# A change to a kernel

A Trainium2 kernel in Tile. Each change is traced through the code before it is run; then its result is given, and at the end why.

## The inputs

From the reference program:

~~~python
D_MODEL = 1024
BATCH = 1
SEQ = 512
DEPTH = 2
GRID_W = 64
CTX_LEN = 256
HEAD_DIM = 128
ROPE_THETA = 10000.0
EPS = 1e-6
NEG_INF = -1e30
RET_HEADS = 4
RET_DK = HEAD_DIM
RET_DV = HEAD_DIM
RET_WIDTH = RET_HEADS * RET_DV
RET_CHUNK = 128
ATT_Q_HEADS = 4
ATT_KV_HEADS = 2
ATT_GROUP = ATT_Q_HEADS // ATT_KV_HEADS
ATT_WIDTH = ATT_Q_HEADS * HEAD_DIM
ATT_KV_WIDTH = ATT_KV_HEADS * HEAD_DIM
WINDOW = 128
ATT_BLOCK = 128
EVEN_SPLITS = (RET_WIDTH, 2 * RET_WIDTH, 3 * RET_WIDTH, 4 * RET_WIDTH, 4 * RET_WIDTH + ATT_WIDTH, 4 * RET_WIDTH + ATT_WIDTH + ATT_KV_WIDTH)
EVEN_IN = 4 * RET_WIDTH + ATT_WIDTH + 2 * ATT_KV_WIDTH
EVEN_OUT = RET_WIDTH + ATT_WIDTH
HG_DK = 128
HG_HEADS = D_MODEL // HG_DK
HG_DV = D_MODEL // HG_HEADS
HG_FWIDTH = HG_HEADS * HG_DK
HG_VWIDTH = HG_HEADS * HG_DV
HG_CHUNK = 16
ODD_SPLITS = (HG_FWIDTH, 2 * HG_FWIDTH, 3 * HG_FWIDTH, 3 * HG_FWIDTH + HG_VWIDTH)
ODD_IN = 3 * HG_FWIDTH + 2 * HG_VWIDTH
MOE_GROUPS = 4
MOE_TOP_K = 2
~~~

The reference program's inputs, by name, type and shape:

~~~text
x: float32 [1, 512, 1024]
c: float32 [1, 1024]
ctx: float32 [1, 256, 1024]
c_ctx: float32 [1024]
ada_w: float32 [2, 1024, 6144]
ada_b: float32 [2, 6144]
norm_w: float32 [2, 2, 1024]
final_norm_w: float32 [1024]
ev_w_in: float32 [1, 1024, 3072]
ev_w_out: float32 [1, 1024, 1024]
ret_decay_raw: float32 [1, 2, 4]
att_sink: float32 [1, 4]
od_w_in: float32 [1, 1024, 5120]
od_w_out: float32 [1, 1024, 1024]
hg_lb_logits: float32 [2, 1024]
hg_norm_w: float32 [1, 128]
moe_wg: float32 [2, 1024, 4]
moe_bg: float32 [2, 4]
moe_we: float32 [2, 4, 1024, 8]
moe_be: float32 [2, 4, 8]
moe_w1: float32 [2, 32, 1024, 512]
moe_w3: float32 [2, 32, 1024, 512]
moe_w2: float32 [2, 32, 512, 1024]
~~~

## The kernel

This version passes the check below. Parts that the changes do not touch are left out, as marked.

~~~python
import math
from contextlib import ExitStack
import numpy as np
import concourse.bass as bass
import concourse.tile as tile
from concourse import mybir
F32 = mybir.dt.float32
F16 = mybir.dt.float16
BF = mybir.dt.bfloat16
I32 = mybir.dt.int32
AF = mybir.ActivationFunctionType
ALU = mybir.AluOpType
AX = mybir.AxisListType
PSUM = bass.MemoryType.PSUM
DRAM = bass.MemoryType.DRAM
D = 1024
NCTX = 256
NX = 512
NT = 768
SCALE = 128 ** -0.5
EPS = 1e-6
NE = 32
CAP = 96
NOV = 16
NCOL = NE + NOV
BIG = 1.0e6
WS = 2.0 ** 10
HS = 2.0 ** 5
YS = (2.0 ** 4, 2.0 ** 2)
UN = 1.0 / (WS * HS)
QS = 2.0 ** 4
PS = 2.0 ** 10
CONST_COLS = {}
def const_arrays():
    out = {}
    def put(group, name, a):
        a = np.asarray(a, np.float32)
        parts = out.setdefault(group, [])
        CONST_COLS[name] = (group, sum(p.shape[1] for p in parts), a.shape[1])
        parts.append(a)
    p = np.arange(128)
    rows = lambda a: np.tile(np.asarray(a)[None, :], (128, 1))
# ... lines 43 to 51 left out
    col = np.tile(np.arange(64, dtype=np.float32), 8)
# ... lines 53 to 68 left out
CONSTS = const_arrays()
class Kern:
    def __init__(s, ctx, tc, A):
        s.tc, s.nc, s.A, s.ctx = tc, tc.nc, A, ctx
        s.dbg = {k[4:]: v for k, v in A.items() if k.startswith("dbg_")}
        s.tog = 0
    def dump(s, name, view_out, tile_ap):
        if name in s.dbg:
            s.nc.gpsimd.dma_start(view_out(s.dbg[name]), tile_ap)
    def copy(s, out, in_, scale=None):
        s.tog ^= 1
        if s.tog:
            s.nc.scalar.activation(out, in_, AF.Copy, scale=1.0 if scale is None else scale)
        elif scale is None:
            s.nc.vector.tensor_copy(out, in_)
        else:
            s.nc.vector.tensor_scalar(out, in_, scale, None, op0=ALU.mult)
    def pool(s, name, bufs=1, side=None, psum=False):
        kw = dict(space=PSUM) if psum else {}
        return s.tc.tile_pool(name=name, bufs=bufs, side=side, reuse_waits="tile", **kw)
    def wtile(s, name):
        s.wn += 1
        r = s.rings[s.wn % len(s.rings)]
        return r.tile([128, 2048], F32, tag="w", name=name)
# ... lines 93 to 105 left out
    def wsplit(s, views, shape, pool, name="ws", raw=None, v=None, late=False):
# ... lines 107 to 109 left out
        hi = pool.tile([128, 2048], F16, tag=name + "h", name=name + "h").rearrange("p (a b) -> p a b", a=a)
        lo = pool.tile([128, 2048], F16, tag=name + "l", name=name + "l").rearrange("p (a b) -> p a b", a=a)
# ... lines 112 to 118 left out
    def mm(s, ps, lhsT, rhs, first, last):
        return s.nc.tensor.matmul(ps, lhsT, rhs, start=first, stop=last)
    def pace(s, ins, after, wait=True):
        cl = mybir.DependencyClass.Sync if wait else mybir.DependencyClass.NoSync
        s.tc.add_manual_dep(ins.ins, after.ins.name, mybir.DependencyInfo(cl, mybir.DependencyReason.DATA), reason="pace")
    def mm3(s, ps, L, R, f, first, last):
        fl, fr = f
        s.mm(ps, fl(L[0]), fr(R[0]), first, False)
        s.mm(ps, fl(L[0]), fr(R[1]), False, False)
        return s.mm(ps, fl(L[1]), fr(R[0]), False, last)
    def build(s):
        nc, tc, A, ctx = s.nc, s.tc, s.A, s.ctx
        s.const = ctx.enter_context(s.pool("const"))
        s.rings = [ctx.enter_context(s.pool("ring", bufs=4, side="right"))]
        s.wn = 0
        s.dram = ctx.enter_context(tc.tile_pool(name="dram", bufs=1, space=DRAM))
        s.small = ctx.enter_context(s.pool("small", bufs=3))
        s.xres = s.dram.tile([NT, D], F32, name="xres")
        s.xmid = [s.dram.tile([NT, D], F32, name=f"xmid{i}") for i in range(2)]
        s.h2d = [s.dram.tile([NT, D], F32, name=f"h2d{i}") for i in range(2)]
        s.yd = [s.dram.tile([2 * NT, D], F32, name=f"yd{i}") for i in range(2)]
        s.modd = [[s.dram.tile([8, 512], F32, name=f"modd{l}_{g}") for g in range(3)] for l in range(2)]
# ... lines 141 to 147 left out
    def cload(s, group, pool, q):
        n = CONSTS[group].shape[1]
        t = pool.tile([128, n], F32, name="c" + group)
        q.dma_start(t, s.A[group])
        for k, (g, o, w) in CONST_COLS.items():
            if g == group:
                s.C[k] = t[:, o:o + w]
    def consts(s, ps):
# ... lines 156 to 158 left out
        s.mhalf = s.const.tile([128, 8], F32, name="mhalf")
        nc.gpsimd.memset(s.mhalf, -0.5)
        rows = s.adap.tile([128, 128], F32, name="vrows")
# ... lines 162 to 170 left out
        s.vfm = s.const.tile([128, 128], F32, name="vfm")
        t = ps.tile([128, 512], F32, tag="g", name="vps")
        nc.tensor.transpose(t[:, :128], rows, s.ident)
        nc.vector.tensor_copy(s.vfm, t[:, :128])
        s.cT = s.adap.tile([128, 8, 2, 16], F32, name="cT")
        sc = s.adap.tile([128, 16], F32, name="silc")
# ... lines 177 to 180 left out
    def ada(s, l, g, ps):
        nc, A = s.nc, s.A
        def rows(dst, src, n):
            for j in range(n):
                nc.gpsimd.dma_start(dst[32 * j:32 * j + 32], src[:, j * 512:(j + 1) * 512].to_broadcast([32, 512]))
        ab = s.adap.tile([128, 512], F32, name="adab")
        rows(ab, A["ada_b"][l:l + 1, 2048 * g:2048 * g + 2048], 4)
        if g == 2:
            nb = s.adap.tile([128, 512], F32, name="adan")
            rows(nb, A["norm_w"][l, 1:2], 2)
        pt = ps.tile([128, 512], F32, tag="a", name="adaps")
# ... lines 192 to 197 left out
        m = s.adap.tile([128, 512], F32, name="modr")
        nc.vector.tensor_tensor(m, pt, ab, op=ALU.add)
        if g == 0:
            t = ps.tile([128, 512], F32, tag="a", name="modt")
            for cb in range(4):
                nc.tensor.transpose(t[:, cb * 128:(cb + 1) * 128], m[:, cb * 128:(cb + 1) * 128], s.ident)
            fm = s.const.tile([128, 2, 2, 8], F32, name=f"modfm{l}")
            tv = t.rearrange("p (cb part j r) -> p part j cb r", cb=4, part=2, j=2)
            nw = s.small.tile([128, 8], F32, name="nwh", bufs=1)
# ... lines 207 to 214 left out
        else:
# ... lines 216 to 218 left out
            t = ps.tile([128, 512], F32, tag="a", name="modt")
# ... lines 220 to 222 left out
            s.modr[l][g] = s.const.tile([128, 2 - l, 8], F32, name=f"modr{l}{g}")
# ... lines 224 to 226 left out
    def ada_half(s, hf, ps):
        nc, A = s.nc, s.A
        ab = s.adap.tile([128, 512], F32, tag=("adab", "adan")[hf], name="adah")
# ... lines 230 to 233 left out
        pt = ps.tile([128, 512], F32, tag="a", name="adaps")
# ... lines 235 to 244 left out
        m = s.adap.tile([128, 512], F32, tag="modr", name="modh")
        nc.vector.tensor_tensor(m, pt, ab, op=ALU.add)
        t = ps.tile([128, 512], F32, tag="a", name="modt")
        for cb in range(4):
            s.ada_end = nc.tensor.transpose(t[:, cb * 128:(cb + 1) * 128], m[:, cb * 128:(cb + 1) * 128], s.ident)
        if hf == 0:
            s.modfm[0] = s.const.tile([128, 2, 2, 8], F32, name="modfm0")
            s.nwh = s.small.tile([128, 8], F32, name="nwh", bufs=1)
# ... lines 253 to 255 left out
        u = s.small.tile([128, 2, 4, 2], F32, name="adau", bufs=2)
# ... lines 257 to 263 left out
    def ada_steps(s, ps, groups):
        for l, g in groups:
            yield from s.ada(l, g, ps)
    def mod_bc(s, l, part, st, pool, tag, q=None):
        t = pool.tile([128, D], F32, tag=tag, name=tag, bufs=1)
        g, pp = divmod(part, 2)
        src = s.modd[l][g].rearrange("(j st) n -> st j n", st=2)[st:st + 1, 2 * pp:2 * pp + 2]
        (q or s.nc.gpsimd).dma_start(t.rearrange("p (j n) -> p j n", j=2), src.to_broadcast([128, 2, 512]))
        return t
    def rstd(s, xt, junk, eng=None):
        nc = s.nc
        ss = s.small.tile([128, 1], F32, name="ss", bufs=4)
        nc.scalar.activation(junk, xt, AF.Square, accum_out=ss)
        v = s.small.tile([128, 1], F32, name="vv", bufs=4)
        (eng or nc.vector).tensor_scalar(v, ss, 1.0 / D, EPS, op0=ALU.mult, op1=ALU.add)
        r = s.small.tile([128, 1], F32, name="rr", bufs=4)
        nc.gpsimd.tensor_tensor(r, v, s.mhalf[:, 0:1], op=ALU.pow)
        return r
    def transpose8(s, dst, src, ps, tag):
        for hf in range(2):
            t = ps.tile([128, 512], F32, tag=tag, name="tp")
            for c in range(4):
                k = hf * 4 + c
                s.nc.tensor.transpose(t[:, c * 128:(c + 1) * 128], src[:, k * 128:(k + 1) * 128], s.ident)
            s.copy(dst(hf), t.rearrange("p (c n) -> p c n", c=4))
    def modulate(s, l, xn, hT, ks):
        nc = s.nc
        fm = s.modfm[l]
        for st, c0, c1 in ((0, NCTX, NT), (1, 0, NCTX)):
            for k in ks:
                sc, sh = fm[:, 1, st, k:k + 1], fm[:, 0, st, k:k + 1]
                nc.scalar.activation(hT[0][:, k, c0:c1], xn[:, k, c0:c1], AF.Identity, scale=sc, bias=sh)
                nc.vector.tensor_scalar(xn[:, k, c0:c1], xn[:, k, c0:c1], sc, sh, op0=ALU.mult, op1=ALU.add)
                nc.vector.tensor_tensor(hT[1][:, k, c0:c1], xn[:, k, c0:c1], hT[0][:, k, c0:c1], op=ALU.subtract)
    def halves(s, pool, shape, name, bufs=1):
        return [pool.tile(shape, F16, tag=name + x, name=name + x, bufs=bufs) for x in "hl"]
    def split_to(s, dst, src, scale):
        s.nc.scalar.activation(dst[0], src, AF.Copy, scale=scale)
        s.nc.vector.scalar_tensor_tensor(dst[1], src, scale, dst[0], op0=ALU.mult, op1=ALU.subtract)
    def proj_fm(s, ps, w, c0, hT, t0, t1):
        p = ps.tile([128, 512], F32, tag="g", name="px")[:, :t1 - t0]
        for k in range(8):
            s.mm3(p, w, hT, (lambda a: a[:, k, c0:c0 + 128], lambda a: a[:, k, t0:t1]), k == 0, k == 7)
        return p
    def proj_tm(s, ps, hT, t, ws, n):
        p = ps.tile([128, 512], F32, tag="g", name="pv")[:, :n]
        m = 8 // len(ws)
        for k in range(8):
            s.mm3(p, hT, ws[k // m], (lambda a: a[:, k, t * 128:(t + 1) * 128], lambda a: a[:, k % m]), k == 0, k == 7)
        return p
    def even(s):
        nc, tc, A = s.nc, s.tc, s.A
        with ExitStack() as es:
            pa = es.enter_context(s.pool("ev"))
            mid, es2 = ExitStack(), ExitStack()
            psp = es.enter_context(s.pool("evps", psum=True))
            class PS:
                def tile(_, shape, dt, tag, name):
                    return psp.tile(shape, dt, tag=tag, name=name, bufs={"g": 2, "s": 3, "t": 1, "o": 1, "a": 1}[tag])
# ... lines 323 to 326 left out
            proj = ExitStack()
            pwo = es2.enter_context(s.pool("evwo", side="right"))
            hT = s.halves(proj.enter_context(s.pool("evH", side="right")), [128, 8, NT], "hT")
            pw = mid.enter_context(s.pool("evwt", bufs=2))
            stage = ExitStack()
            st_ = stage.enter_context(s.pool("evstage", bufs=2))
            xnT = st_.tile([128, 8, NT], F32, name="xnT", bufs=1)
# ... lines 334 to 338 left out
            def x_tile(i, t):
                xt = st_.tile([128, D], F32, name="xt", bufs=5)
                nc.sync.dma_start(xt, s.src_rows(0, t))
                r = s.rstd(xt, junk[:, i * D:(i + 1) * D])
                nc.vector.tensor_scalar(xt, xt, r, None, op0=ALU.mult)
                s.transpose8(lambda hf: xnT[:, hf * 4:hf * 4 + 4, t * 128:(t + 1) * 128], xt, ps, "s")
# ... lines 345 to 360 left out
            sink = s.const.tile([128, 2, 4], F32, name="sink")
            nc.sync.dma_start(sink[:, 0], A["att_sink"].to_broadcast([128, 4]))
            lg = s.const.tile([128, 8], F32, name="lg")
# ... lines 364 to 367 left out
            def rope(dst, px):
                rot = wk.tile([128, 512], F32, name="rot")
                for q in range(4):
                    o = q ^ 1
                    nc.scalar.activation(rot[32 * q:32 * q + 32], px[32 * o:32 * o + 32], AF.Copy)
                nc.vector.tensor_tensor(rot, rot, s.C["ropes"], op=ALU.mult)
                t1 = wk.tile([128, 512], F32, name="t1")
                nc.vector.tensor_tensor(t1, px, s.C["ropec"], op=ALU.mult)
                nc.vector.tensor_tensor(t1, t1, rot, op=ALU.add)
                s.split_to(dst, t1, 1.0)
            def roped(w, c0, dst):
                rope([x[:, NCTX:] for x in dst], s.proj_fm(ps, w, c0, hT, NCTX, NT))
                s.split_to([x[:, :NCTX] for x in dst], s.proj_fm(ps, w, c0, hT, 0, NCTX), UN * QS)
# ... lines 381 to 398 left out
            lgx = s.const.tile([128, 3, 4], F32, name="lgx")
# ... lines 400 to 402 left out
            dl = ph.tile([128, 896], F32, name="dl")
# ... lines 404 to 410 left out
            for h in range(4):
# ... lines 412 to 422 left out
                gt = wk.tile([128, 1280], F32, tag="gt", name="gt")
# ... lines 424 to 428 left out
                if h == 3:
                    proj.close()
                    pool = es2.enter_context(s.pool("evwo2", side="right"))
                    wo[0][0] = s.wsplit(None, [4, 512], pool, "wo00", v=s.wo_load(wov, 0, 0))
                    raws = [s.wo_load(wov, a, 1) for a in range(2)]
                    def last():
                        wo[1] = [s.wsplit(None, [4, 512], pool, f"wo{a}1", v=raws[a], late=True) for a in range(2)]
# ... lines 436 to 440 left out
    def attend(s, g, b, aq, ak, av, y, sink, wk, ps):
# ... lines 442 to 444 left out
        mx = s.small.tile([128, 2, 2], F32, name="amx")
        sb = wk.tile([128, 2, 640], F32, tag="A", name="asb")
        pc = ps.tile([128, 512], F32, tag="s", name="spc")
        for hh in range(2):
            qb = lambda a: a[:, hh, b * 128:(b + 1) * 128]
            s.mm3(pc[:, hh * 256:hh * 256 + 256], aq, ak, (qb, lambda a: a[:, g, :NCTX]), True, True)
            if nl:
                sp = ps.tile([128, 512], F32, tag="s", name="sp")
# ... lines 453 to 460 left out
        ng = s.small.tile([128, 2], F32, name="ang")
        sc = SCALE / QS ** 2
        nc.vector.scalar_tensor_tensor(ng, mx[:, :, 1], -sc, sink[:, 1, 2 * g:2 * g + 2], op0=ALU.mult, op1=ALU.min)
        es = s.small.tile([128, 2], F32, name="aes")
        nc.vector.tensor_tensor(es, ng, sink[:, 0, 2 * g:2 * g + 2], op=ALU.add)
        nc.scalar.activation(es, es, AF.Exp)
        sm = s.small.tile([128, 2, 2], F32, name="asm")
        n = nl * 128 + 256
# ... lines 469 to 474 left out
        den = s.small.tile([128, 2], F32, name="aden")
        nc.vector.tensor_tensor(den, sm[:, :, 1], es, op=ALU.add)
        if nl:
            nc.vector.tensor_tensor(den, den, sm[:, :, 0], op=ALU.add)
# ... lines 479 to 482 left out
        pt = wk.tile([128, 2, 5, 256], F16, tag="gt", name="apt")
        pt = [pt[:, 0], pt[:, 1]]
        for i0 in range(0, len(kbs), 2):
            m_ = min(2, len(kbs) - i0)
            tp = ps.tile([128, 512], F32, tag="t", name="atp")
# ... lines 488 to 492 left out
        o = ps.tile([128, 512], F32, tag="o", name="ao")
# ... lines 494 to 497 left out
    def retain(s, h, qk, v, gt, y, lg, lgx, dl, wk, ps, step, last):
        nc = s.nc
        strips = wk.tile([128, 1536], F32, tag="A", name="strips")
# ... lines 501 to 507 left out
        e1 = wk.tile([128, 2, 128], F32, name="e1", bufs=1)
# ... lines 509 to 516 left out
        for ctx_, q0, n, tiles, tag in ((0, NCTX, NX, (0, 1, 2, 3, 4, 5), "o"), (1, 0, NCTX, (0, 1), "t")):
            o = ps.tile([128, 512], F32, tag=tag, name="ro")[:, :n]
            for i, J in enumerate(tiles):
                sp = ps.tile([128, 512], F32, tag="s", name="rs")[:, :n]
# ... lines 521 to 526 left out
                a = wk.tile([128, 512], F32, name="t1")[:, :n]
                nc.vector.scalar_tensor_tensor(a, sp, SCALE / QS, d, op0=ALU.mult, op1=ALU.mult)
                a2 = [x[:, :n] for x in s.halves(wk, [128, 512], "ra", bufs=3)]
                s.split_to(a2, a, 1.0)
                s.mm3(o, v, a2, (lambda x: x[:, J, h * 128:(h + 1) * 128], lambda x: x), i == 0, i == len(tiles) - 1)
                if i % 2:
                    step()
            sq = wk.tile([128, 512], F32, name="t1")[:, :n]
            nc.scalar.activation(sq, o, AF.Square, scale=QS ** -2)
            ms = ps.tile([128, 512], F32, tag="s", name="rms")[:, :n]
# ... lines 537 to 543 left out
        for q0, n, o, sq in parts:
            nc.scalar.activation(sq, sq, AF.Exp, scale=-0.5)
            t = wk.tile([128, 512], F32, name="rot")[:, :n]
# ... lines 547 to 549 left out
    def src_rows(s, l, t):
        A = s.A
        if l == 0:
            return A["ctx"][0, t * 128:(t + 1) * 128] if t < 2 else A["x"][0, (t - 2) * 128:(t - 1) * 128]
        return s.xres[t * 128:(t + 1) * 128]
    def wo_load(s, w_out, a, b):
        wv = w_out.rearrange("(k p) n -> p k n", p=128)
        return s.wload(wv[:, a * 4:a * 4 + 4, b * 512:(b + 1) * 512], [4, 512])
    def route_prep(s, l, streams, ps, tag):
# ... lines 559 to 565 left out
        for st in streams:
            V.tensor_tensor(q, wge, s.modr[l][1][:, st][:, :, None].to_broadcast([128, 8, 36]), op=ALU.mult)
            V.tensor_reduce(red, q.rearrange("p k n -> p n k"), axis=AX.X, op=ALU.add)
            lb = ps.tile([128, 512], F32, tag=tag, name="lb")[:, :36]
            s.mm(lb, s.C["ones"], red, True, True)
            s.bgm[st] = s.const.tile([128, 36], F32, tag="bgm", name="bgm", bufs=2)
            V.scalar_tensor_tensor(s.bgm[st], lb, 128.0, bge, op0=ALU.mult, op1=ALU.add)
    def mix_out(s, l, y, yc0, wo, tiles, ks, ps, tags):
        nc, tc, A = s.nc, s.tc, s.A
        T = len(tiles)
        un = 1.0 / (WS * YS[l])
        with ExitStack() as es:
            R = s.route_state(l, T)
            with ExitStack() as es2:
# ... lines 580 to 582 left out
                wge = bp.tile([128, 8, 36], F32, name="wge")
# ... lines 584 to 586 left out
                for j, (n, b) in enumerate(order):
                    t = tiles[n]
                    i, c0, st = t - (6 - T), t * 128 - yc0, int(t < 2)
                    if b == 0:
                        if n == 0 or st != int(tiles[n - 1] < 2):
                            m2, m4, m3 = [s.mod_bc(l, part, st, bp, f"m{part}") for part in (2, 4, 3)]
                        xrs[n] = wk.tile([128, D], F32, name="oxr")
# ... lines 594 to 597 left out
                    p = ps.tile([128, 512], F32, tag=tags["po"][j % 3], name="po")
# ... lines 599 to 608 left out
                    xT = wk.tile([128, 8, 128], F32, name="oxT", bufs=1)
                    for hf in range(2):
                        tp = ps.tile([128, 512], F32, tag=tags["tp"], name="tp")
# ... lines 612 to 615 left out
                    lp = ps.tile([128, 512], F32, tag=tags["lp"], name="lp")
                    for k in range(8):
                        s.mm(lp[:, :36], xT[:, k], wge[:, k], k == 0, k == 7)
                    r = s.rstd(xr, wk.tile([128, D], BF, tag="r12", name="ojk", bufs=1))
                    h2 = wk.tile([128, D], F32, name="oh2", bufs=1)
                    nc.vector.scalar_tensor_tensor(h2, xr, r, m4, op0=ALU.mult, op1=ALU.mult)
                    hp = wk.tile([128, D], F32, name="ohp", bufs=1)
# ... lines 623 to 627 left out
    def route_state(s, l, T):
        nc = s.nc
        c = lambda shape, nm, dt=F32: s.const.tile(shape, dt, tag=nm, name=f"{nm}{l}")
        R = dict(l=l, T=T, oh=c([128, T, 2, 32], "roh"), pos=c([128, T, 2], "rpos"), gate=c([128, T, 2], "rgate"),
                 cb=c([128, 2 * T + 1, 32], "rcb", BF), tab=[])
        nc.gpsimd.memset(R["cb"][:, T], 0.0)
        if l == 0:
            s.tri = s.const.tile([128, 2, 128], BF, name="tri")
            nc.gpsimd.tensor_tensor(s.tri[:, 0], s.C["ltri"], s.ident, op=ALU.subtract)
            nc.gpsimd.memset(s.tri[:, 1], 1.0)
        s.R = R
        return R
    def route_tile(s, R, m, i, lp, r, bgm, wk, ps):
        nc, V, C = s.nc, s.nc.vector, s.C
        T = R["T"]
        oh, pos, gate, cb = R["oh"][:, i], R["pos"][:, i], R["gate"][:, i], R["cb"]
        n = [0]
        def tl(shape, dt=F32, bufs=2):
            n[0] += 1
            return wk.tile(shape, dt, name=f"r{n[0]}", bufs=bufs)
        L = tl([128, 36])
        V.scalar_tensor_tensor(L, lp[:, :36], r, bgm, op0=ALU.mult, op1=ALU.add)
        G, E = L[:, 0:4], L[:, 4:36]
# ... lines 651 to 670 left out
        pp = ps.tile([128, 512], F32, tag=R["tags"]["lp"], name="pp")[:, :32]
# ... lines 672 to 683 left out
        eg = tl([128, 4])
        nc.scalar.activation(eg, G, AF.Exp, bias=gs[:, 0:1], accum_out=gs[:, 1:2])
        V.tensor_tensor(gs[:, 2:3], m8[:, 1:2], m8[:, 0:1], op=ALU.subtract)
        nc.scalar.activation(gs[:, 2:3], gs[:, 2:3], AF.Exp)
        V.tensor_scalar(gs[:, 3:4], gs[:, 2:3], 1.0, gs[:, 1:2], op0=ALU.add, op1=ALU.mult)
        V.reciprocal(gate[:, 0:1], gs[:, 3:4])
        V.tensor_tensor(gate[:, 1:2], gs[:, 2:3], gate[:, 0:1], op=ALU.mult)
        for k in range(2):
            V.tensor_scalar(rhs[:, k, 2], oh[:, k], gate[:, k:k + 1], None, op0=ALU.mult)
        if m == 0:
            R["ps"] = [ps.tile([128, 512], F32, tag=t, name="tab" + t)[:, :96] for t in R["tags"]["tab"]]
        sl = tl([128, 2, 2, 128], bufs=1)
        for g, nm in enumerate(("p64", "p32")):
            for k in range(2):
                V.tensor_scalar(sl[:, g, k], C[nm], pos[:, k:k + 1], None, op0=ALU.is_equal)
                s.mm(R["ps"][g], sl[:, g, k], rhs[:, k].rearrange("p a b -> p (a b)"), m == 0 and k == 0, m == T - 1 and k == 1)
    def table(s, R, tp, g, n, wk, name):
        nc, V = s.nc, s.nc.vector
        tv = tp.rearrange("p (a b) -> p a b", a=3)
        mul, half = ((2.0, "half"), (4.0, "quart"))[g]
        z = wk.tile([128, 2, n], F32, tag="r8" if name == "m" else "tz" + name, name="tz" + name, bufs=2 if name == "m" else 1)
        V.tensor_scalar(z, tv[:, 0:2], 0.0, BIG, op0=ALU.is_equal, op1=ALU.mult)
        u = wk.tile([128, 2, n], F32, tag="r8" if name == "m" else "tu" + name, name="tu" + name, bufs=2 if name == "m" else 1)
        V.tensor_scalar(u, tv[:, 0:2], mul, s.C[half], op0=ALU.mult, op1=ALU.add)
        ix = s.const.tile([128, 2, n], I32, name=f"ix{name}{g}{R['l']}")
        V.tensor_tensor(ix, u, z, op=ALU.add)
        gt = s.const.tile([128, n], F32, name=f"gt{name}{g}{R['l']}")
        nc.scalar.activation(gt, tv[:, 2], AF.Copy)
        return ix, gt
    def tables(s, R, ps, wk):
        R["tab"] = [s.table(R, R["ps"][g], g, 32, wk, "m") for g in range(2)]
        T = R["T"]
        pp = ps.tile([128, 512], F32, tag=R["tags"]["lp"], name="cnt")[:, :32]
        s.mm(pp, s.tri[:, 1], R["cb"][:, 2 * T], True, True)
        R["tot"] = s.const.tile([128, 32], F32, tag="tot", name=f"tot{R['l']}")
        s.nc.vector.tensor_copy(R["tot"], pp)
        R["fl"] = s.const.tile([128, 32], I32, tag="fl", name=f"fl{R['l']}")
        s.nc.vector.tensor_scalar(R["fl"], R["tot"], 64.0, None, op0=ALU.is_gt)
    def overflow(s, R, mp, bank):
        nc, V, C = s.nc, s.nc.vector, s.C
        T, l = R["T"], R["l"]
        J = 2 * T
        n = [0]
        def tl(shape, dt=F32):
            n[0] += 1
            return mp.tile(shape, dt, name=f"o{n[0]}")
        def tt(o, a, b, op):
            V.tensor_tensor(o, a, b, op=op)
        tot = R["tot"]
        pkf = R["pos"].rearrange("p t k -> p (t k)")
        ohf = R["oh"].rearrange("p t k e -> p (t k) e")
        ge = tl([128, J, 8])
        tt(ge, pkf[:, :, None].to_broadcast([128, J, 8]), C["capm"][:, None, :].to_broadcast([128, J, 8]), ALU.is_ge)
        jj = tl([128, J])
        V.tensor_reduce(jj, ge, axis=AX.X, op=ALU.add)
        slot = tl([128, J])
        V.scalar_tensor_tensor(slot, jj, -float(CAP), pkf, op0=ALU.mult, op1=ALU.add)
        oe = tl([128, 32, 8])
        tt(oe, tot[:, :, None].to_broadcast([128, 32, 8]), C["capm"][:, None, :].to_broadcast([128, 32, 8]), ALU.is_gt)
        ov = tl([128, 3, 32])
        V.tensor_reduce(ov[:, 0], oe, axis=AX.X, op=ALU.add)
        V.tensor_tensor_scan(ov[:, 1], C["all1"][:, :32], ov[:, 0], 0.0, ALU.mult, ALU.add)
        tt(ov[:, 2], ov[:, 1], ov[:, 0], ALU.subtract)
        ob = C["iota48"][:, None, 0:NOV].to_broadcast([128, 32, NOV])
        om = tl([128, 2, 32, NOV])
        tt(om[:, 0], ob, ov[:, 2, :, None].to_broadcast([128, 32, NOV]), ALU.is_ge)
        tt(om[:, 1], ob, ov[:, 1, :, None].to_broadcast([128, 32, NOV]), ALU.is_lt)
        tt(om[:, 0], om[:, 0], om[:, 1], ALU.mult)
        tt(om[:, 0], om[:, 0], C["iota48"][:, 0:32, None].to_broadcast([128, 32, NOV]), ALU.mult)
        oef = tl([128, NOV])
        V.tensor_reduce(oef, om[:, 0].rearrange("p e b -> p b e"), axis=AX.X, op=ALU.add)
        oi = s.const.tile([128, NOV + 1], I32, name=f"oi{l}")
        V.tensor_copy(oi[:, 0:NOV], oef)
        V.tensor_copy(oi[:, NOV:NOV + 1], ov[:, 1, 31:32])
        tmp = tl([128, J, 32])
        tt(tmp, ohf, ov[:, None, 2].to_broadcast([128, J, 32]), ALU.mult)
        oc = tl([128, J])
        V.tensor_reduce(oc, tmp, axis=AX.X, op=ALU.add)
        tt(oc, oc, jj, ALU.add)
        j0 = tl([128, J])
        V.tensor_scalar(j0, jj, 0.0, None, op0=ALU.is_gt)
        tt(oc, oc, j0, ALU.mult)
        o16 = tl([128, J, NOV])
        tt(o16, C["iota48"][:, None, 1:NOV + 1].to_broadcast([128, J, NOV]), oc[:, :, None].to_broadcast([128, J, NOV]),
           ALU.is_equal)
        rhs = tl([128, J, 3, NOV])
        tv = C["tok6" if T == 6 else "tok4"][:, :4 * T].rearrange("p (j a) -> p j a", a=2)
        for i in range(2):
            tt(rhs[:, :, i], o16, tv[:, :, i:i + 1].to_broadcast([128, J, NOV]), ALU.mult)
        gf = R["gate"].rearrange("p t k -> p (t k)")
        tt(rhs[:, :, 2], o16, gf[:, :, None].to_broadcast([128, J, NOV]), ALU.mult)
        R["otab"] = []
        for g, nm in enumerate(("p64", "p32")):
            sl = mp.tile([128, J, 128], F32, name="osl")
            tt(sl, C[nm][:, None, :].to_broadcast([128, J, 128]), slot[:, :, None].to_broadcast([128, J, 128]), ALU.is_equal)
            tp = bank[:, 128 + 128 * g:128 + 128 * g + 3 * NOV]
            for j in range(J):
                s.mm(tp, sl[:, j], rhs[:, j].rearrange("p a b -> p (a b)"), j == 0, j == J - 1)
            R["otab"].append(s.table(R, tp, g, NOV, mp, f"o{g}"))
        R["oi"] = oi
    def moe(s, l):
        nc, tc, A = s.nc, s.tc, s.A
        ntok = (6, 4)[l] * 128
        w1 = A["moe_w1"][l].rearrange("e (p k) n -> e p k n", p=128)
        w3 = A["moe_w3"][l].rearrange("e (p k) n -> e p k n", p=128)
        w2 = A["moe_w2"][l].rearrange("e (k p) n -> e p k n", p=128)
        hv = [s.h2d[l][:ntok].rearrange("t (h n) -> (t h) n", h=m) for m in (2, 4)]
        yv = [s.yd[l][:2 * ntok].rearrange("t (h n) -> (t h) n", h=m) for m in (2, 4)]
        with ExitStack() as es:
            rb = es.enter_context(s.pool(f"ringb{l}", bufs=(2, 3)[l], side="right"))
            ra = es.enter_context(s.pool(f"ringa{l}", bufs=4, side="right"))
            rc = es.enter_context(s.pool(f"ringc{l}", side="right")) if l == 0 else rb
            mp = es.enter_context(s.pool(f"moe{l}"))
            wk = es.enter_context(s.pool(f"moew{l}", bufs=2))
            pst = es.enter_context(s.pool(f"moet{l}", bufs=2, psum=True))
            psa = es.enter_context(s.pool(f"moea{l}", bufs=3, psum=True))
            pso = es.enter_context(s.pool(f"moeo{l}", psum=True))
            psy = es.enter_context(s.pool(f"moey{l}", bufs=2, psum=True))
            NG = 4
            hg = []
            for i in range(NG):
                a = mp.tile([128, 512], F32, name=f"hga{i}")
                b = mp.tile([128, 256], F32, name=f"hgb{i}")
                nc.gpsimd.memset(a, 0.0)
                nc.gpsimd.memset(b, 0.0)
                hg.append((a, b))
            scat, turn, chain, gathers = [], [0], [], []
            ahead = [-1, -1, -2, -2] + [[0, 0, 1, 1, 2, 2, 3, 3, 5, 5], [0, 0, 0, 1, 1, 1, 2, 2, 3, 3]][l]
            def columns(e):
                return [(ix[:, 0, e:e + 1], ix[:, 1, e:e + 1], gt[:, e:e + 1]) for ix, gt in s.R["tab"]]
            def gather(e, cols):
                for g, m in ((0, 2), (1, 4)):
                    i = nc.gpsimd.indirect_dma_start(
                        out=hg[e % NG][g], out_offset=None, in_=hv[g],
                        in_offset=bass.IndirectOffsetOnAxis(ap=cols[g][0], axis=0),
                        bounds_check=ntok * m - 1, oob_is_err=False)
                    if e in (0, 1):
                        tc.keep_in_program_order(i)
                    gathers.append(i)
            def scatter(yt, cols, g):
                m = (2, 4)[g]
                i = nc.gpsimd.indirect_dma_start(
                    out=yv[g], out_offset=bass.IndirectOffsetOnAxis(ap=cols[g][1], axis=0),
                    in_=yt, in_offset=None, bounds_check=2 * ntok * m - 1, oob_is_err=False)
                for j in (scat if len(scat) < 2 * NE else scat[:2 * NE - 2] + scat[2 * NE:]):
                    tc.declare_no_dep(i.ins, j.ins, reason="other rows")
                scat.append(i)
            def at(wv, e, k0, k1):
                if isinstance(e, int):
                    return wv[e, :, k0:k1]
                return wv[bass.ds(e, 1), :, k0:k1].rearrange("a p k n -> (a p) k n")
            def wdma(e, dst, src):
                x = nc.sync.dma_start(dst, src)
                if isinstance(e, int):
                    if chain:
                        s.pace(x, chain[-1], False)
                    if len(chain) < len(ahead):
                        if ahead[len(chain)] >= 0:
                            s.pace(x, s.marks[ahead[len(chain)]])
                        elif ahead[len(chain)] == -2:
                            s.pace(x, s.oxr1, True)
                    elif len(chain) < len(ahead) + 2:
                        s.pace(x, gathers[3])
                    chain.append(x)
            def load13(e):
                r = []
                for a in range(2):
                    t = (ra, ra, ra, ra, rb, rb, rc)[turn[0] % 7].tile([128, 2, 4, 512], F32, name="mw")
                    turn[0] += 1
                    for i, wv in enumerate((w1, w3)):
                        wdma(e, t[:, i], at(wv, e, 4 * a, 4 * a + 4))
                    r.append(t)
                return r
            def load2(e):
                r = [s.wtile("mw").rearrange("p (a b) -> p a b", a=2) for _ in range(2)]
                for a in range(2):
                    wdma(e, r[a], at(w2, e, 2 * a, 2 * a + 2))
                return r
            def xpose(e, g):
                n = (4, 2)[g]
                x = wk.tile([128, n, 128], F32, name="xa" if g == 0 else "xb")
                t = pst.tile([128, 512], F32, tag="t", name="xt")
                for c in range(n):
                    i = nc.tensor.transpose(t[:, c * 128:(c + 1) * 128], hg[e % NG][g][:, c * 128:(c + 1) * 128], s.ident)
                    if e < 2:
                        tc.keep_in_program_order(i)
                v = t[:, :n * 128].rearrange("p (c n) -> p c n", c=n)
                if g == 0:
                    nc.scalar.activation(x, v, AF.Copy)
                else:
                    nc.vector.tensor_copy(x, v)
                return x
            zero = mp.tile([128, 256], BF, name="zero")
            nc.gpsimd.memset(zero, 0.0)
            def when(e, work, out):
                if e not in flag:
                    flag[e] = nc.values_load(s.R["fl"][0:1, e:e + 1], engines=[mybir.EngineType.PE], min_val=0, max_val=1)
                with tc.If(flag[e] > 0) as c:
                    work()
                with c.Else():
                    s.mm(out[:, :256], zero[:, :128], zero, True, True)
            def up_a(w, x):
                pa = psa.tile([128, 512], F32, tag="a", name="pa")
                for k in range(8):
                    wt = w[k // 4][:, :, k % 4]
                    for h in range(2):
                        s.mm(pa[64 * h:64 * h + 64], x[:, k % 4, 64 * (k // 4):64 * (k // 4) + 64],
                             wt[:, :, h * 256:h * 256 + 256], k == 0, k == 7)
                return pa
            def up_b(pb, w, x):
                for k in range(8):
                    wt = w[k // 4][:, :, k % 4]
                    for q in range(4):
                        s.mm(pb[32 * q:32 * q + 32, :256], x[:, k % 2, 32 * (k // 2):32 * (k // 2) + 32],
                             wt[:, :, q * 128:q * 128 + 128], k == 0, k == 7)
            def gate(g, p, c0, n):
                nc.scalar.activation(g[:, c0:c0 + n], p[:, :n], AF.Silu)
                nc.vector.tensor_tensor(g[:, c0:c0 + n], g[:, c0:c0 + n], p[:, n:2 * n], op=ALU.mult)
            def gxpose(g):
                t = pst.tile([128, 512], F32, tag="t", name="gt")
                for c in range(3):
                    nc.tensor.transpose(t[:, c * 128:(c + 1) * 128], g[:, c * 128:(c + 1) * 128], s.ident)
                gT = wk.tile([128, 384], F32, name="gT")
                nc.vector.tensor_copy(gT, t[:, :384])
                return gT
            def down_a(w, gT, cols):
                ya = psy.tile([128, 512], F32, tag="y", name="ya")
                for f in range(4):
                    wt = w[f // 2][:, f % 2]
                    lh = gT[:, (f % 2) * 128 + 64 * (f // 2):(f % 2) * 128 + 64 * (f // 2) + 64]
                    for h in range(2):
                        s.mm(ya[64 * h:64 * h + 64], lh, wt[:, h * 512:h * 512 + 512], f == 0, f == 3)
                sa = wk.tile([128, 512], F32, name="sa")
                if l == 0:
                    nc.scalar.activation(sa, ya, AF.Copy, scale=cols[0][2])
                else:
                    nc.vector.scalar_tensor_tensor(sa, ya, cols[0][2], m5a, op0=ALU.mult, op1=ALU.mult)
                scatter(sa, cols, 0)
            def down_b(yb, w, gT):
                for f in range(4):
                    wt = w[f // 2][:, f % 2]
                    for q in range(4):
                        s.mm(yb[32 * q:32 * q + 32, :256], gT[:, 256 + 32 * f:288 + 32 * f], wt[:, q * 256:q * 256 + 256], f == 0, f == 3)
            def tail_b(yb, cols):
                sb = wk.tile([128, 256], F32, name="sb")
                if l == 0:
                    nc.vector.tensor_scalar(sb, yb[:, :256], cols[1][2], None, op0=ALU.mult)
                else:
                    nc.vector.scalar_tensor_tensor(sb, yb[:, :256], cols[1][2], m5b, op0=ALU.mult, op1=ALU.mult)
                scatter(sb, cols, 1)
            pbt = lambda: psa.tile([128, 512], F32, tag="a", name="pb")
            ybt = lambda: psy.tile([128, 512], F32, tag="y", name="yb")
            flag = {}
            gather(0, columns(0))
            gather(1, columns(1))
            if l == 1:
                m5a, m5b = mp.tile([128, 512], F32, name="m5a"), mp.tile([128, 256], F32, name="m5b")
                for t, m in ((m5a, 2), (m5b, 4)):
                    n = D // m
                    for i in range(m):
                        src = s.modd[1][2][4 + 2 * (i * n // 512):5 + 2 * (i * n // 512), i * n % 512:i * n % 512 + n]
                        s.pace(nc.gpsimd.dma_start(t[128 // m * i:128 // m * (i + 1)], src.to_broadcast([128 // m, n])), gathers[3], False)
            w2t = [load2(0), load2(1)]
            w13 = [load13(0), load13(1), load13(2)]
            xs = {0: [xpose(0, 0), xpose(0, 1)]}
            g, pb, yb, gT = {}, {}, {}, {}
            for e in range(NE + 1):
                if e < NE:
                    if e + 2 < NE:
                        gather(e + 2, columns(e + 2))
                    if 0 < e < NE - 2:
                        w13.append(load13(e + 2))
                    if e > 1:
                        w2t.append(load2(e))
                if e:
                    gate(g[e - 1], pb[e - 1], 256, 128)
                if e < NE:
                    pa = up_a(w13[e], xs[e][0])
                if e:
                    gT[e - 1] = gxpose(g[e - 1])
                if e + 1 < NE:
                    xs[e + 1] = [xpose(e + 1, 0), xpose(e + 1, 1)]
                if e < NE:
                    g[e] = wk.tile([128, 384], F32, name="gg")
                    gate(g[e], pa, 0, 256)
                if e > 1:
                    tail_b(yb[e - 2], columns(e - 2))
                if e:
                    down_a(w2t[e - 1], gT[e - 1], columns(e - 1))
                if e < NE:
                    pb[e] = pbt()
                    when(e, lambda: up_b(pb[e], w13[e], xs[e][1]), pb[e])
                if e:
                    yb[e - 1] = ybt()
                    when(e - 1, lambda: down_b(yb[e - 1], w2t[e - 1], gT[e - 1]), yb[e - 1])
                if e == 8:
                    s.overflow(s.R, mp, pso.tile([128, 512], F32, name="ov"))
                if e == 16:
                    nov = nc.values_load(s.R["oi"][0:1, NOV:NOV + 1], min_val=0, max_val=NOV)
            tail_b(yb[NE - 1], columns(NE - 1))
            if l == 1:
                big = lambda pool: pool.tile([128, 2, 4, 512], F32, name="mw").rearrange("p a b c -> p (a b c)")
                fin = s.final_load(big(ra), big(ra))
            else:
                s.vraw = s.vload(0)
            with tc.For_i(0, nov, 1) as o:
                cols = []
                for ix, gt in s.R["otab"]:
                    c = wk.tile([128, 2], I32, name="ocol")
                    nc.vector.tensor_copy(c[:, 0:1], ix[:, 0, bass.ds(o, 1)])
                    nc.vector.tensor_copy(c[:, 1:2], ix[:, 1, bass.ds(o, 1)])
                    g = wk.tile([128, 1], F32, name="ogate")
                    nc.vector.tensor_copy(g, gt[:, bass.ds(o, 1)])
                    cols.append((c[:, 0:1], c[:, 1:2], g))
                e = nc.values_load(s.R["oi"][0:1, bass.ds(o, 1)], engines=[mybir.EngineType.SP], min_val=0, max_val=NE - 1)
                gather(NE, cols)
                w, wd = load13(e), load2(e)
                pa = up_a(w, xpose(NE, 0))
                xb, p = xpose(NE, 1), pbt()
                up_b(p, w, xb)
                gg = wk.tile([128, 384], F32, name="gg")
                gate(gg, pa, 0, 256)
                gate(gg, p, 256, 128)
                t = gxpose(gg)
                down_a(wd, t, cols)
                p = ybt()
                down_b(p, wd, t)
                tail_b(p, cols)
            if l == 1:
                s.final(fin, big(ra), big(ra), big(rb))
    def combine_load(s, l, t, wk, ntok):
        nc = s.nc
        r = [wk.tile([128, D], F32, name=n, bufs=b) for n, b in (("cxm", 3), ("cy0", 3), ("cy1", 3))]
        x = t if l == 0 else t + 2
        nc.sync.dma_start(r[1], s.yd[l][t * 128:(t + 1) * 128])
        nc.sync.dma_start(r[2], s.yd[l][ntok + t * 128:ntok + (t + 1) * 128])
        nc.sync.dma_start(r[0], s.xmid[l][x * 128:(x + 1) * 128])
        return r
    def combine(s, tiles, m5=None, eng=None, pin=False):
        nc = s.nc
        xm, y0, y1 = tiles
        i = (eng or nc.gpsimd).tensor_tensor(y0, y0, y1, op=ALU.add)
        if pin:
            s.tc.keep_in_program_order(i)
        if m5 is not None:
            i = nc.vector.tensor_tensor(y0, y0, m5, op=ALU.mult)
            if pin:
                s.tc.keep_in_program_order(i)
        nc.vector.tensor_tensor(y0, y0, xm, op=ALU.add)
        return y0
    def vload(s, b):
        win = s.A["od_w_in"][0].rearrange("(k p) n -> p k n", p=128)
        return [s.wload(win[:, 4 * a:4 * a + 4, 3072 + 512 * b:3584 + 512 * b], [4, 512]) for a in range(2)]
    def odd(s):
        nc, tc, A = s.nc, s.tc, s.A
        V = nc.vector
        with ExitStack() as es:
            pa = es.enter_context(s.pool("od"))
            mid, es2, proj = ExitStack(), ExitStack(), ExitStack()
            psp = es.enter_context(s.pool("odps", psum=True))
            class PS:
                def tile(_, shape, dt, tag, name):
                    return psp.tile(shape, dt, tag=tag, name=name, bufs={"g": 3, "s": 2, "t": 2, "o": 1}[tag])
            ps = PS()
            y = s.halves(pa, [128, 8, NX], "oyT")
            pw = es2.enter_context(s.pool("odwt", bufs=4, side="right"))
            hT = s.halves(proj.enter_context(s.pool("odH", side="right")), [128, 8, NT], "hT")
            win = A["od_w_in"][0].rearrange("(k p) n -> p k n", p=128)
            ph = mid.enter_context(s.pool("odh"))
            v = ph.tile([128, 6, D], F32, name="ov")
            fm = s.modfm[1]
            with s.pool("odstage", bufs=2) as st_:
                vweights = lambda raws: [s.wsplit(None, [4, 512], pw, v=v_) for v_ in raws]
                with tc.manual_schedule(engines={mybir.EngineType.SP}):
                    wv = vweights(s.vraw)
                    m5 = [s.mod_bc(0, 5, 1, st_, "m5_1", nc.sync)]
                    cl = [s.combine_load(0, 0, st_, NT)]
                    cl.append(s.combine_load(0, 1, st_, NT))
                    wv1 = vweights(s.vload(1))
                    m5 = [s.mod_bc(0, 5, 0, st_, "m5_0", nc.sync)] + m5
                    cl.append(s.combine_load(0, 2, st_, NT))
                for t in range(6):
                    sti = 0 if t >= 2 else 1
                    if t < 3:
                        cl.append(s.combine_load(0, t + 3, st_, NT))
                    xt = s.combine(cl[t], m5[sti], nc.gpsimd if t else V, t == 1)
                    if t >= 2:
                        nc.gpsimd.dma_start(s.xres[t * 128:(t + 1) * 128], xt)
                    xn = st_.tile([128, D], F32, name="xn")
                    r = s.rstd(xt, xn)
                    nc.scalar.activation(xn, xt, AF.Copy, scale=r)
                    for hf in range(2):
                        tp = ps.tile([128, 512], F32, tag="t", name="tp")
                        for c in range(4):
                            k = hf * 4 + c
                            nc.tensor.transpose(tp[:, c * 128:(c + 1) * 128], xn[:, k * 128:(k + 1) * 128], s.ident)
                        h32 = st_.tile([128, 4, 128], F32, name="h32")
                        bc = lambda part: fm[:, part, sti, 4 * hf:4 * hf + 4, None].to_broadcast([128, 4, 128])
                        hs = [x[:, 4 * hf:4 * hf + 4, t * 128:(t + 1) * 128] for x in hT]
                        V.tensor_tensor(h32, tp.rearrange("p (c n) -> p c n", c=4), bc(1), op=ALU.mult)
                        V.tensor_tensor(h32, h32, bc(0), op=ALU.add)
                        nc.scalar.activation(hs[0], h32, AF.Copy)
                        V.tensor_tensor(hs[1], h32, hs[0], op=ALU.subtract)
                    for b, w in enumerate((wv, wv1)):
                        nc.scalar.activation(v[:, t, b * 512:b * 512 + 512], s.proj_tm(ps, hT, t, w, 512), AF.Copy, scale=UN)
            wk = mid.enter_context(s.pool("odw"))
            lb = ph.tile([128, 7, 8], F32, name="lb")
            l0, l1 = s.vfm[:, 56:64], s.vfm[:, 64:72]
            V.tensor_tensor(lb[:, 0], l0, l1, op=ALU.max)
            V.tensor_tensor(lb[:, 1], l0, lb[:, 0], op=ALU.subtract)
            V.tensor_tensor(lb[:, 2], l1, lb[:, 0], op=ALU.subtract)
            nc.scalar.activation(lb[:, 1:3], lb[:, 1:3], AF.Exp)
            V.tensor_tensor(lb[:, 1], lb[:, 1], lb[:, 2], op=ALU.add)
# ... lines 1097 to 1101 left out
            rst = ph.tile([128, 6, 128], F32, name="rst")
# ... lines 1103 to 1105 left out
            for h in range(8):
                def wpair(c0, c1):
                    return s.wsplit([win[:, :, c + h * 128:c + h * 128 + 128] for c in (c0, c1)], [8, 256], pw)
# ... lines 1109 to 1115 left out
                sg = wk.tile([128, 2, NT], F32, name="sig", bufs=2)
# ... lines 1117 to 1119 left out
                gs = wk.tile([128, NX], F32, name="gs", bufs=2)
# ... lines 1121 to 1123 left out
                q = wk.tile([128, NX], F32, name="q", bufs=2)
                V.tensor_scalar(q, s.proj_fm(ps, wq, 0, hT, NCTX, NT), UN, None, op0=ALU.mult)
                if h == 7:
                    proj.close()
                    pool = es2.enter_context(s.pool("odwo", side="right"))
                    raws = [s.wo_load(wov, a, 1) for a in range(2)]
                    def last():
                        wo[1] = [s.wsplit(None, [4, 512], pool, f"wo{a}1", v=raws[a], late=True) for a in range(2)]
# ... lines 1132 to 1135 left out
    def hgrn(s, h, q, sg, gs, v, y, lb, wk, ps, last):
        nc = s.nc
        V = nc.vector
        R2 = range(2)
        lf = wk.tile([128, 2, NT], F32, tag="lk", name="lf")
# ... lines 1141 to 1143 left out
        a = wk.tile([128, 2, NT], F32, name="a")
# ... lines 1145 to 1147 left out
        kp = wk.tile([128, 2, NT], F32, tag="lk", name="kp")
        ge = wk.tile([128, 2, 6], F32, name="ge", bufs=2)
# ... lines 1150 to 1159 left out
        qp = wk.tile([128, 2, NX], F32, name="qp")
        nc.scalar.activation(qp, al, AF.Exp)
        V.tensor_tensor(qp, qp, q2, op=ALU.mult)
        eq = wk.tile([128, 2, 1024], F32, name="eq")
        ek = wk.tile([128, 2, 1024], F32, name="ek")
        def sides(d, n):
            hn = n // 2
            return (slice(hn, n), slice(0, hn), hn - 1) if d == 0 else (slice(0, hn), slice(hn, n), hn)
# ... lines 1168 to 1192 left out
        sps = [ps.tile([128, 512], F32, tag="s", name="hs") for d in R2]
# ... lines 1194 to 1209 left out
        for d in R2:
            sp = sps[d]
            am = wk.tile([128, 4, 128], F32, tag="am", name="am", bufs=2)
# ... lines 1213 to 1215 left out
            kt = wk.tile([128, 5, 128], F32, name="kt", bufs=1)
            for i0, m in ((0, 4), (4, 1)):
                tp = ps.tile([128, 512], F32, tag="t", name="ktp")
# ... lines 1219 to 1222 left out
            S = wk.tile([128, 5, 128], F32, name="S", bufs=2)
            for i in range(5):
                t = order[i]
                u = ps.tile([128, 512], F32, tag="t", name="u")[:, :128]
# ... lines 1227 to 1235 left out
        o = ps.tile([128, 512], F32, tag="o", name="ho")
# ... lines 1237 to 1241 left out
        sq = wk.tile([128, 512], F32, tag="am", name="hsq", bufs=2)
        nc.scalar.activation(sq, o, AF.Square)
        ms = ps.tile([128, 512], F32, tag="s", name="hms")
# ... lines 1245 to 1250 left out
        s.split_to([x[:, h] for x in y], gs, 0.5 * UN * YS[1])
    def final_load(s, a, b):
        q = s.nc.sync
        xm = a.rearrange("p (t d) -> p t d", t=4)
        for t in range(4):
            q.dma_start(xm[:, t], s.xmid[1][(t + 2) * 128:(t + 3) * 128])
        fw = b[:, D:2 * D]
        q.dma_start(fw, s.A["final_norm_w"].rearrange("(a d) -> a d", a=1).to_broadcast([128, D]))
        return xm, fw
    def final(s, fin, a, b, c):
        nc = s.nc
        xm, fw = fin
        y0, y1, o = [x.rearrange("p (t d) -> p t d", t=4) for x in (a, b, c)]
        yv = s.yd[1][:2 * NX].rearrange("(k t p) d -> k p t d", k=2, p=128)
# ... lines 1265 to 1276 left out
def body(tc, A):
    with ExitStack() as ctx:
        Kern(ctx, tc, A).build()
_INS = ['x', 'c', 'ctx', 'c_ctx', 'ada_w', 'ada_b', 'norm_w', 'final_norm_w', 'ev_w_in', 'ev_w_out', 'ret_decay_raw',
        'att_sink', 'od_w_in', 'od_w_out', 'hg_lb_logits', 'hg_norm_w',
        'moe_w1', 'moe_w3', 'moe_w2']
def layouts(inputs):
    we = np.asarray(inputs["moe_we"]).transpose(0, 2, 1, 3).reshape(2, D, 32)
    wge = np.concatenate([np.asarray(inputs["moe_wg"]), we], 2).reshape(2, 8, 128, 36).transpose(0, 2, 1, 3)
    bge = np.concatenate([np.asarray(inputs["moe_bg"]), np.asarray(inputs["moe_be"]).reshape(2, 32)], 1)
    return {**CONSTS, "wge": np.ascontiguousarray(wge), "bge": np.ascontiguousarray(bge)}
def kernel(**inputs):
# ... lines 1289 to 1295 left out
    for k, a in arrays.items():
        A[k[3:]] = nc.dram_tensor(k, a.shape, mybir.dt.from_np(a.dtype), kind="ExternalInput").ap()
    A["out"] = nc.dram_tensor("out0", (1, NX, D), F32, kind="ExternalOutput").ap()
# ... lines 1299 to 1303 left out
~~~

## The check

Each version is built for the chip and then run in the instruction-level simulator with its race detector on. The run must end, and the outputs must be finite and agree with the reference within bounds. A version can fail by a data race, a semaphore race, a deadlock, NaN or inf, wrong values, a read of memory that it has not written, or a refusal by the build. The simulator fills memory that was never written with NaN and refuses most reads of bytes that still belong to an earlier tile. Tile gives a tile its slot at its first write; tiles of one tag take their slots in the order in which the code first writes them, while other ready work may be reordered; a deadlock over slots is found when the kernel is built.

## Change 1, to the kernel above

~~~diff
--- before.py
+++ after.py
@@ -791,8 +791,9 @@
         yv = [s.yd[l][:2 * ntok].rearrange("t (h n) -> (t h) n", h=m) for m in (2, 4)]
         with ExitStack() as es:
             rb = es.enter_context(s.pool(f"ringb{l}", bufs=(2, 3)[l], side="right"))
-            ra = es.enter_context(s.pool(f"ringa{l}", bufs=4, side="right"))
-            rc = es.enter_context(s.pool(f"ringc{l}", side="right")) if l == 0 else rb
+            ra = es.enter_context(s.pool(f"ringa{l}", bufs=(4, 3)[l], side="right"))
+            rc = es.enter_context(s.pool(f"ringc{l}", side="right"))
+            ring = [ra] * (4, 3)[l] + [rb] * (2, 3)[l] + [rc]
             mp = es.enter_context(s.pool(f"moe{l}"))
             wk = es.enter_context(s.pool(f"moew{l}", bufs=2))
             pst = es.enter_context(s.pool(f"moet{l}", bufs=2, psum=True))
@@ -808,7 +809,7 @@
                 nc.gpsimd.memset(b, 0.0)
                 hg.append((a, b))
             scat, turn, chain, gathers = [], [0], [], []
-            ahead = [-1, -1, -2, -2] + [[0, 0, 1, 1, 2, 2, 3, 3, 5, 5], [0, 0, 0, 1, 1, 1, 2, 2, 3, 3]][l]
+            ahead = [-1, -1, -2, -2] + [[0, 0, 1, 1, 2, 2, 3, 3, 5, 5, 5, 5], [0, 0, 0, 1, 1, 1, 3, 3, 3, 3, 3, 3]][l]
             def columns(e):
                 return [(ix[:, 0, e:e + 1], ix[:, 1, e:e + 1], gt[:, e:e + 1]) for ix, gt in s.R["tab"]]
             def gather(e, cols):
@@ -848,7 +849,7 @@
             def load13(e):
                 r = []
                 for a in range(2):
-                    t = (ra, ra, ra, ra, rb, rb, rc)[turn[0] % 7].tile([128, 2, 4, 512], F32, name="mw")
+                    t = ring[turn[0] % 7].tile([128, 2, 4, 512], F32, name="mw")
                     turn[0] += 1
                     for i, wv in enumerate((w1, w3)):
                         wdma(e, t[:, i], at(wv, e, 4 * a, 4 * a + 4))
~~~

### Trace

1. The diff, hunk by hunk.
 - Pools in `moe`: `ra` goes from 4 to `(4, 3)[l]` buffers. `rc` becomes its own one-buffer pool for both layers, and a new list `ring` has 4+2+1 or 3+3+1 entries.
 - `ahead`: two more entries per layer. For l=1, two marks also move from 2 to 3.
 - `load13`: the literal tuple becomes `ring[turn[0] % 7]`. The tile shape and the tag `mw` stay.

2. Does the space grow? One `[128, 2, 4, 512]` F32 tile is 16384 bytes per partition. For l=0 the slots are 4+2+1 = 7 before and after. For l=1 they were 4+3 = 7, `rc` being `rb`, and are now 3+3+1 = 7. The total is unchanged at 114688 bytes.

3. Is `ring` always 7 long and equal to the pool depths? For l=0 it is `ra ra ra ra rb rb rc`, exactly the old tuple. For l=1 it is `ra ra ra rb rb rb rc`: three, three and one uses per round. In the unrolled expert loop each tile therefore meets its slot again 7 turns later, as before. Turn 7 takes the `ra` slot of turn 0, which experts 0's matmuls release. That closes for the 32 experts.

4. Do the longer `ahead` lists index something missing? The order of `wdma` is `load2(0)`, `load2(1)` (4 entries), then `load13(0..2)` (12 entries): 16, and `len(ahead)` is now 16. Entries 16 and 17 are the first two of `load13(3)`, and take `gathers[3]`, already appended by `gather(1, ...)`. Marks up to 5 (l=0) and 3 (l=1) were indexed before. Where the marks are appended is left out. These are pacing edges; the tile dependencies still protect the bytes. Nothing here fails on the printed lines.

5. Who else takes tiles from `ra`? For l=1, `fin = s.final_load(big(ra), big(ra))` and `s.final(fin, big(ra), big(ra), big(rb))`. `big` makes a tile named `mw`, the same tag as `load13`. The diff did not touch these lines, while `ra` lost a slot.

6. Slots of `ra`, l=1, after the experts. `load13` ran 3 times up front and for e=1..29, so 32 calls and 64 turns. The last expert used turns 62 (62 % 7 = 6, `rc`) and 63 (0, `ra`), both released once its matmuls end. `final_load` then writes `xm` into the first tile and `fw` into the second: two slots taken, one free. Both return as `fin` and are unpacked in `final` after the loop by `xm, fw = fin`, so they stay live across `tc.For_i`.

7. In the loop, `load13(e)` traces turns 64 and 65: 64 % 7 = 1 and 65 % 7 = 2, both `ra`. So `w[0]` takes the third slot and `w[1]` needs a fourth. Formerly that was exactly 4. Who could free one? `xm` and `fw` only after the loop. `w[0]` only when its last readers finish, `up_a` and `up_b` at k=0..3. In the written order, `up_a` at k=4 reads `w[1]` before `up_b` starts, so `w[0]` waits on `w[1]` and `w[1]` waits on `w[0]`.

8. Correction to step 7: the `up_b` matmuls at k=0..3 need only `w[0]`, `xb` and `p`. A scheduler that reorders ready work could put them ahead of `up_a` at k=4 and so free `w[0]`. The cycle in the loop is likely, not certain.

9. After the loop, does `final` fit? `y0` and `y1` are two more `ra` tiles, beside `xm` and `fw`: four tiles, three slots. The fourth, by first write, can only enter when `xm`, `fw` or the other y tile is finished. In the order of printed `combine` (`y0 + y1`, then `+ xm`), `y0`, `y1` and `xm` would be live together, and `fw` scales the normalised sum at the end. The arithmetic of `final` is left out, so an order that uses up `xm` before `y1` is loaded cannot be excluded.

10. `big(rb)` for `o` is safe: `rb` keeps 3 slots. Layer 0 has no `big` call. Its ring is unchanged, so nothing arises there.

11. Weighing: space, indices and pacing close. The fault is the slot count of `ra` in layer 1: two held by `fin`, with two more wanted in the overflow loop and again in `final`, out of three. Passing would need favourable reordering at both places. The forecast is a slot deadlock found when the kernel is built.

Verdict before the run: it deadlocks (chance of passing: 7 in 100).

### Result

The version deadlocked.

~~~text
DeadlockException: Deadlock detected!
Tile mw_17884 (needed by I-17846, BassTileLoopBlock from kernel.py::990) is waiting for a slot of tag 'mw' (without tag= or offset=, a tile's tag is its name) of pool 'ringa1' (bufs=3); only 2 of that tag's slots are held (by mw_17839, mw_17840), but this control-flow block can't start until as many are free as its body uses.
If the tiles on a line above must be live at the same time, raise bufs= for their tag or give some of them another tag.
  line 1300, in kernel: with tile.TileContext(nc) as tc:
~~~

## Trying a fix

Steps 6 and 7 found it: `mw_17839` and `mw_17840` are the two `fin` tiles in `ringa1` (bufs=3), and the loop body wants two more, `mw_17884` among them. `fin` must leave `ra`; `ringb1` is unused by the loop and also clears step 9's shortage.

~~~diff
--- before.py
+++ after.py
@@ -985,5 +985,5 @@
             if l == 1:
                 big = lambda pool: pool.tile([128, 2, 4, 512], F32, name="mw").rearrange("p a b c -> p (a b c)")
-                fin = s.final_load(big(ra), big(ra))
+                fin = s.final_load(big(rb), big(rb))
             else:
                 s.vraw = s.vload(0)
~~~

The loop's turns 64 and 65 now find all three `ra` slots, and `y0` and `y1` fit there afterwards. In `rb`, `xm`, `fw` and `o` fill exactly three slots, with no loop tile beside them. The space total is unchanged. What remains is a race or ordering fault hidden behind the build's refusal, from the new ring or the longer `ahead`; the build had already scheduled up to the loop, which makes a deadlock before it unlikely. Chance of passing: 91 in 100.

The patched version passed the check.

The pass confirms that the loop and `final` fit once `fin` leaves `ra`; the patched version was not run on a chip. The message gives only numbered names for the two held tiles; the code makes them `fin`'s, and the patch, which moved only those two, bears that out. The patch cures the fault and keeps the change. `fin` now waits for the slots of turns 59 and 60. By the same count one tile in `rb` and one in `rc` would also fit, but that was not run.

## Why change 1 failed

The rule comes from the message: a control-flow block "can't start until as many are free as its body uses". Tiles that are read after the loop keep their slots across it, so each tag of a pool needs the slots of the held tiles and the slots of that tag that the body uses together. In the passing kernel `ra` had four slots in layer 1: 2 held + 2 used.

On a chip. The build stops while the instructions are being ordered, so no program exists and nothing reaches a chip.

The trace in hindsight. Steps 5 to 7 decided it: the two tiles of `fin`, and turns 64 and 65 on `ra`. The mechanism at the end of step 7 is false: only two slots were held, so `w[0]` never took the third, and the loop block stopped before any wait between `w[0]` and `w[1]`. False too is step 8, "The cycle in the loop is likely, not certain": the block needs its slots before it starts, so no order inside the body helps. Step 11 repeats it: "Passing would need favourable reordering at both places"; at the loop no reordering suffices. Step 9's second shortage, in `final`, rested partly on left-out lines and was not run; the patched version lacks it, with `y0`, `y1` alone in `ra` and `xm`, `fw`, `o` filling `rb`. Its pass bears out step 3 on the ring and settles step 4's open point on the longer `ahead` lists.

To carry over. When a change takes slots from a pool, count for each tag of that pool the tiles held across every control-flow block plus the slots of that tag that the block's body uses, including users such as `big(ra)` that the diff leaves alone.
